# Four-block trunk: hybrid attention, dense MLP, state-space, mixture of experts

A Trainium2 kernel in Tile, and a series of changes to it. Each change is traced through the code, then its result is given.

The kernel keeps 256 tokens by 1024 channels in `x` and takes them through the stages `hyb`, `dense`, `ssm` and `moe`. `load` streams weights into the `raw` ring, and `split` cuts the projection weights into F32R high and low parts, which `mm3` multiplies with three matmuls into PSUM, whose banks have the tags `pa`, `pb` and `pc`. ScalarE and VectorE take results out of PSUM and compute activations, softmaxes and norms. In the hybrid stage seven Python generators are advanced step by step from a string of letters, which fixes the code order of their instructions. Data dependencies and slot releases order the engines, and each stage opens its own SBUF pools.

## The inputs

The reference program's inputs, by name, type and shape:

~~~text
x: float32 [1, 256, 1024]
c: float32 [1, 1024]
hyb_norm: float32 [1, 1024]
hyb_mod_w: float32 [1, 1024, 3072]
hyb_mod_b: float32 [1, 3072]
hyb_w_in: float32 [1, 1024, 2856]
gla_gk_up: float32 [1, 16, 256]
gla_gk_bias: float32 [1, 256]
gla_out_norm: float32 [1, 128]
nsa_cmp_pe: float32 [1, 2, 32, 64]
nsa_cmp_w1: float32 [1, 2, 2048, 256]
nsa_cmp_w2: float32 [1, 2, 256, 64]
hyb_w_out: float32 [1, 1024, 1024]
dense_norm: float32 [1, 1024]
dense_mod_w: float32 [1, 1024, 3072]
dense_mod_b: float32 [1, 3072]
dense_w_gu: float32 [1, 1024, 5632]
dense_w_down: float32 [1, 2816, 1024]
ssm_norm: float32 [1, 1024]
ssm_mod_w: float32 [1, 1024, 3072]
ssm_mod_b: float32 [1, 3072]
ssm_w_in: float32 [1, 1024, 5152]
ssm_conv_w: float32 [1, 4, 3072]
ssm_conv_b: float32 [1, 3072]
ssm_dt_bias: float32 [1, 32]
ssm_a_log: float32 [1, 32]
ssm_d: float32 [1, 32]
ssm_gate_norm: float32 [1, 2048]
ssm_w_out: float32 [1, 2048, 1024]
moe_norm: float32 [1, 1024]
moe_mod_w: float32 [1, 1024, 3072]
moe_mod_b: float32 [1, 3072]
moe_router: float32 [1, 1024, 8]
moe_w_gu: float32 [1, 8, 1024, 7168]
moe_w_down: float32 [1, 8, 3584, 1024]
final_norm: float32 [1024]
~~~

## The kernel

This version passes the check below. Parts that the changes do not touch are left out, as marked.

~~~python
from contextlib import ExitStack
import numpy as np
import concourse.bass as bass
import concourse.tile as tile
from concourse import mybir
from concourse._compat import with_exitstack
F32 = mybir.dt.float32
BF16 = mybir.dt.bfloat16
F32R = mybir.dt.float32r
I32 = mybir.dt.int32
AF = mybir.ActivationFunctionType
OP = mybir.AluOpType
AX = mybir.AxisListType
D, T, KD = 1024, 256, 8
EPS = 1e-6
NEG = -1e30
FD = 2816
FE = 3584
NE = 8
NCH = FE // 512
MODS = ("hyb", "dense", "ssm", "moe")
_PC, _pc_w = {}, 0
# ... lines 23 to 33 left out
_CS_EARLY = _CS["gmask"][0]
def _consts():
    i = np.arange(128)
    c = np.zeros((128, _cs_w), np.float32)
    def put(n, a):
        s, w = _CS[n]
        a = np.asarray(a, np.float32)
        c[:a.shape[0], s:s + w] = a.reshape(a.shape[0], w)
# ... lines 42 to 45 left out
    put("iota", np.tile(i, (128, 1)))
    e = np.arange(8)
    put("eprev", np.tile((e[None, :] < e[:, None]).reshape(1, 64), (128, 1)))
# ... lines 49 to 74 left out
def _layout(v):
# ... lines 76 to 78 left out
    def cols(a):
        return a.reshape(-1, 128).T
    def ktile(w, n):
        return w.reshape(w.shape[0] // 128, 128, -1, n).transpose(2, 1, 0, 3)
    def chans(w):
        return ktile(w, 128).reshape(-1, 2, 128, 8, 128).transpose(0, 2, 1, 3, 4)
    pc = np.zeros((128, _pc_w), np.float32)
    def put(n, a):
        s, w = _PC[n]
        pc[:a.shape[0], s:s + w] = a.reshape(a.shape[0], w)
# ... lines 89 to 108 left out
    put("gon", np.tile(f["gla_out_norm"][0], (128, 1)))
# ... lines 110 to 139 left out
def trunk_kernel(ctx: ExitStack, tc: tile.TileContext, d: dict, out: bass.AP, stop=None):
    nc = tc.nc
    V, S, G, PE = nc.vector, nc.scalar, nc.gpsimd, nc.tensor
    PSUM = bass.MemoryType.PSUM
    act = S.activation
    cst = ctx.enter_context(tc.tile_pool(name="cst", bufs=1))
    raw_p = ctx.enter_context(tc.tile_pool(name="raw", bufs=6))
    hl_p = ctx.enter_context(tc.tile_pool(name="hl", bufs=4))
    sm = ctx.enter_context(tc.tile_pool(name="sm", bufs=2))
    ps_p = ctx.enter_context(tc.tile_pool(name="ps", bufs=2, space=PSUM))
    def pbank(tag):
        return ps_p.tile([128, 512], F32, name=tag, bufs=4 if tag == "pa" else 2)
    x = cst.tile([128, 2, D], F32, name="x")
    cs = cst.tile([128, _CS_EARLY], F32, name="cs")
    pc = cst.tile([128, _pc_w], F32, name="pc")
    scb = cst.tile([128, D], F32, name="scb")
# ... lines 156 to 160 left out
    def P(n):
        s, w = _PC[n]
        return pc[:, s:s + w]
    def K(n):
        s, w = _CS[n]
        return cs[:, s:s + w]
    ident = K("ident")
    rings, turn = [(raw_p, 6)], [0]
    def load(ap):
        ap = ap.rearrange("p a b c -> p (a b c)") if len(ap.shape) == 4 else ap.rearrange("p a b -> p (a b)")
        i = turn[0] % sum(n for _, n in rings)
        turn[0] += 1
        for p, n in rings:
            if i < n:
                break
            i -= n
        r = p.tile([128, 2048], F32, name="raw")
        nc.sync.dma_start(r[:, :ap.shape[1]], ap)
        return r[:, :ap.shape[1]]
    def split(r):
        n = r.shape[1]
        hi = hl_p.tile([128, 1024], F32R, name="wh")
        lo = hl_p.tile([128, 1024], F32R, name="wl")
        S.copy(hi[:, :n], r)
        V.tensor_sub(lo[:, :n], r, hi[:, :n].bitcast(F32))
        return hi[:, :n], lo[:, :n]
    def halves(ap):
        r = load(ap)
        n = r.shape[1] // 2
        for j in range(2):
            yield split(r[:, j * n:(j + 1) * n])
    def by_k(w, n):
        return [t.rearrange("p (k n) -> p k n", k=n) for t in w]
    def mm3(ps, a, b, start, stop, **kw):
        PE.matmul(ps, a[0], b[0], start=start, stop=False, **kw)
        PE.matmul(ps, a[0], b[1], start=False, stop=False, **kw)
        PE.matmul(ps, a[1], b[0], start=False, stop=stop, **kw)
    scT = cst.tile([128, 8], F32, name="scT")
    act(scT, P("cT"), AF.Silu)
    silu_c = act(scb, scb, AF.Silu)
    macc = {m: cst.tile([128, 24], F32, name="mac_" + m) for m in MODS}
    junk_p = ctx.enter_context(tc.tile_pool(name="junk", bufs=1))
    def mod_load(m, j0, j1):
        for j in range(j0, j1):
            r = load(d[m + "_mod"][j])
            for q in range(2):
                jk = junk_p.tile([128, D], BF16, name="junk")
                V.scalar_tensor_tensor(jk, r[:, q * D:(q + 1) * D], 1.0, scb, op0=OP.mult, op1=OP.mult,
                                       accum_out=macc[m][:, 2 * j + q:2 * j + q + 1])
    def mod_cols(m, ks=(0, KD)):
        k0, k1 = 2 * ks[0], 2 * ks[1]
        sh, sc = macc[m][:, k0:k1:2], macc[m][:, k0 + 1:k1:2]
        V.tensor_add(macc[m][:, k0:k1], macc[m][:, k0:k1], P(m + "_b")[:, k0:k1])
        V.scalar_tensor_tensor(sc, sc, 1.0, P(m + "_nw")[:, ks[0]:ks[1]], op0=OP.add, op1=OP.mult)
        return sc, sh
    def mod_gate(m):
        g = cst.tile([128, D], F32, name="gate")
        V.tensor_add(macc[m][:, 16:], macc[m][:, 16:], P(m + "_b")[:, 16:])
        for h in range(2):
            ps = pbank("pc")
            for q in range(4):
                k = 4 * h + q
                PE.matmul(ps[:, q * 128:(q + 1) * 128], macc[m][:, 16 + k:17 + k].to_broadcast([128, 128]), ident,
                          start=True, stop=True)
            S.copy(g[:, h * 512:(h + 1) * 512], ps)
        return g
    def rsqrt_(v, shape, pool=None):
        y = (pool or sm).tile(shape, F32, name="rsy")
        t = (pool or sm).tile(shape, F32, name="rst")
        act(t, v, AF.Ln)
        act(y, t, AF.Exp, scale=-0.5)
        V.tensor_mul(t, y, y)
        V.scalar_tensor_tensor(t, t, -0.5, v, op0=OP.mult, op1=OP.mult)
        V.scalar_tensor_tensor(y, t, 1.5, y, op0=OP.add, op1=OP.mult)
        return y
    def exp_ln_after(ins):
        with tc.issue_after(ins.ins):
            S.preload_act_table_set("natural_log_exp_and_others")
    exp_ln_after(silu_c)
    xss = cst.tile([128, 4], F32, name="xss")
    def x_square(b, hf):
        jk = junk_p.tile([128, D], BF16, name="junk")
        act(jk[:, :512], x[:, b, hf * 512:(hf + 1) * 512], AF.Square, accum_out=xss[:, 2 * b + hf:2 * b + hf + 1])
    def x_rstd(b):
        v = sm.tile([128, 1], F32, name="xv")
        V.tensor_add(v, xss[:, 2 * b:2 * b + 1], xss[:, 2 * b + 1:2 * b + 2])
        V.tensor_scalar(v, v, 1.0 / D, EPS, op0=OP.mult, op1=OP.add)
        return rsqrt_(v, [128, 1])
    act_p = ctx.enter_context(tc.tile_pool(name="act", bufs=1))
    def hpair():
        return (act_p.tile([128, KD, T], F32R, name="hh"), act_p.tile([128, KD, T], F32R, name="hl"))
    def split_act(hi, lo, ps, A=None, B=None):
        n = ps.shape[-1]
        if A is None:
            S.copy(hi, ps)
            V.tensor_sub(lo, ps, hi.bitcast(F32))
            return
        act(hi, ps, AF.Identity, bias=B, scale=A)
        f = sm.tile([128, T], F32, name="hf")
        V.tensor_scalar(f[:, :n], ps, A, B, op0=OP.mult, op1=OP.add)
        V.tensor_sub(lo, f[:, :n], hi.bitcast(F32))
    def x_diag(b, y):
        dg = sm.tile([128, 128], F32, name="dg")
        V.tensor_scalar(dg, ident, y, None, op0=OP.mult)
        return dg
    def norm_T(dg, sink):
        for k in range(KD):
            if k % 2 == 0:
                ps = pbank("pb" if k % 4 else "pc")
            o_ = (k % 2) * T
            for b in range(2):
                PE.matmul(ps[:, o_ + b * 128:o_ + (b + 1) * 128], x[:, b, k * 128:(k + 1) * 128], dg[b],
                          start=True, stop=True)
            sink(k, ps[:, o_:o_ + T])
    def norm_h(m, dg):
        A, B = mod_cols(m)
        h = hpair()
        norm_T(dg, lambda k, ps: split_act(h[0][:, k], h[1][:, k], ps, A[:, k:k + 1], B[:, k:k + 1]))
        return h
    def proj_ch(h, w, ps, m=128):
        w3 = by_k(w, KD)
        for k in range(KD):
            mm3(ps, [t[:, k] for t in w3], [h[0][:, k], h[1][:, k]], k == 0, k == KD - 1)
    def proj_pair(h, ap):
        ps = pbank("pb")
        for j, w in enumerate(halves(ap)):
            proj_ch(h, w, ps[:, j * T:(j + 1) * T])
        return ps
    def proj_first(h, aps):
        ws = [by_k(w, KD) for ap in aps for w in halves(ap)]
        pss = [pbank("pa") for _ in range(4)]
        for k in range(KD):
            for w, ps in zip(ws, pss):
                mm3(ps[:, :T], [t[:, k] for t in w], [h[0][:, k], h[1][:, k]], k == 0, k == KD - 1)
        return pss
    def out_proj(act1, w, pa, first, last, banks=range(4)):
        for i in banks:
            b, hf = divmod(i, 2)
            mm3(pa[i], [t[:, b * 128:(b + 1) * 128] for t in act1],
                [t[:, hf * 512:hf * 512 + 512] for t in w], first, last)
    def out_last(acts, ws, pa, gate, first=False):
        dg = []
        for i in range(4):
# ... lines 304 to 306 left out
            t = sm.tile([128, 512], F32, name="res", bufs=1)
# ... lines 308 to 315 left out
    def resets(pool, p, n, c, name="resets"):
        t = pool.tile([p, n], BF16, name=name)
        G.memset(t, 1.0)
        G.memset(t.rearrange("p (a b) -> p a b", b=c)[:, :, 0:1], 0.0)
        return t
    def neg_softplus(pool, xt, shape, names=("sp_e", "sp_l", "sp_t")):
        e = pool.tile(shape, F32, name=names[0])
        l = pool.tile(shape, F32, name=names[1])
        V.scalar_tensor_tensor(l, xt, -1.0, xt, op0=OP.mult, op1=OP.min)
        act(e, l, AF.Exp)
        act(l, e, AF.Ln, bias=1.0)
        t = pool.tile(shape, F32, name=names[2])
        V.tensor_scalar(t, e, 1.0, -1.0, op0=OP.add, op1=OP.add)
        V.tensor_sub(e, e, t)
        V.tensor_add(l, l, e)
        return l
    def dump():
        for b in range(2):
            nc.sync.dma_start(out[0, b * 128:(b + 1) * 128], x[:, b])
# ... lines 335 to 340 left out
    with ExitStack() as hx:
        hp = hx.enter_context(tc.tile_pool(name="hyb", bufs=1))
        hw = hx.enter_context(tc.tile_pool(name="hybw", bufs=2))
        hc = hp.tile([128, _cs_w - _CS_EARLY], F32, name="hc")
        nc.sync.dma_start(hc, d["cs"][:, _CS_EARLY:])
        def KH(n):
            s, w = _CS[n]
            return hc[:, s - _CS_EARLY:s - _CS_EARLY + w]
        xnT = [hp.tile([128, 4, T], F32, name=n) for n in ("mbh", "mbl")]
        def keep(k, ps):
            if k % 2:
                S.copy(xnT[k // 4][:, k % 4], ps)
            else:
                V.tensor_copy(xnT[k // 4][:, k % 4], ps)
# ... lines 355 to 357 left out
        for k in range(KD):
            mod_load("hyb", k, k + 1)
            A, B = mod_cols("hyb", (k, k + 1))
# ... lines 361 to 370 left out
        cmpT = hp.tile([128, 2, T], F32, name="cmpT")
        kT = hp.tile([128, 2, T], F32, name="kT")
        qbT = hp.tile([128, 4, T], F32, name="qbT")
        qa = hp.tile([128, 2, T], F32, name="qa")
        ka = hp.tile([128, 2, T], F32, name="ka")
# ... lines 376 to 381 left out
        vtok = hp.tile([128, 2, 256], F32, name="vtok")
        sig = hp.tile([128, 2, 24], F32, name="sig")
        lrT = hp.tile([16, T], F32, name="lrT")
        va = hp.tile([128, 2, 512], F32, name="va")
        ra = hp.tile([128, 2, 512], F32, name="ra")
        def chan(c):
            ps = pbank("pa")
            for j, w in enumerate(halves(d["w_ch"][c])):
                proj_ch(h, w, ps[:, j * T:(j + 1) * T])
            t, sc = dsts[c]
            act(f2(t), ps, AF.Copy, scale=sc)
        def toks(src, done, extra=0):
            pt = [pbank("pa") for _ in range(2)]
            pe = pbank("pa") if extra else None
            for i in range(2):
                for j, w in enumerate(halves(src[i])):
                    w3 = by_k(w, 2)
                    m = w3[0].shape[2] - extra
                    for q in range(2):
                        k = 4 * i + 2 * j + q
                        for b in range(2):
                            mm3(pt[b][:, :m], [t[:, k, b * 128:(b + 1) * 128] for t in h],
                                [t[:, q, :m] for t in w3], k == 0, k == KD - 1)
                        if extra:
                            mm3(pe[:extra, :T], [t[:, q, m:] for t in w3], [t[:, k] for t in h],
                                k == 0, k == KD - 1)
                yield
            done(pt, pe)
        def sm_done(pt, pe):
            for b in range(2):
                S.copy(vtok[:, b], pt[b][:, :256])
                act(sig[:, b], pt[b][:, 256:280], AF.Exp, scale=-1.0)
            V.tensor_scalar(sig, sig, 1.0, None, op0=OP.add)
            V.reciprocal(sig, sig)
            S.copy(lrT, pe[:16, :T])
# ... lines 417 to 422 left out
        kcT = hp.tile([128, 15], F32, name="kcT")
        vcb = hp.tile([128, 4, 128], F32, name="vcb")
        dup = KH("dup").rearrange("p (g m) -> p g m", g=2)
        cw2 = P("cw2").rearrange("p (a t n) -> p a t n", a=2, t=2)
        blk = hp.tile([128, 16, 2, 16], F32, name="blk")
        G.memset(blk, 0.0)
        def compress(a):
            w1 = [load(d["cw1"][a, e]).rearrange("p (j n) -> p j n", j=8) for e in range(2)]
            pd = pbank("pc")
            for g in range(2):
                PE.matmul(pd[:, g * T:(g + 1) * T], dup[:, g], cmpT[:, a], start=True, stop=True)
                sh = hw.tile([128, T], F32, name="sh")
                S.copy(sh[:64], pd[:64, g * T:(g + 1) * T])
                S.copy(sh[64:, 0:T - 1], pd[64:, g * T + 1:(g + 1) * T])
                for e in range(2):
                    win = sh[:, 16 * e:16 * e + 240].rearrange("p (n s) -> p s n", s=16)
                    pe2 = P("pe")[:, 16 * a + 8 * e:16 * a + 8 * e + 8]
                    V.tensor_add(blk[:, 8 * e:8 * e + 8, g, :15], win[:, 0:16:2],
                                 pe2[:, :, None].to_broadcast([128, 8, 15]))
            yield
            ph = pbank("pc")
            for j in range(16):
                q = 32 * (j % 4)
                PE.matmul(ph[q:q + 32, :256], blk[:, j].rearrange("p g n -> p (g n)"), w1[j // 8][:, j % 8],
                          start=j < 4, stop=j >= 12)
            part = hw.tile([128, 256], F32, name="sh")
            S.copy(part, ph[:, :256])
            pz = pbank("pc")
            for t in range(2):
                PE.matmul(pz[:, t * 32:(t + 1) * 32], part[:, t * 128:(t + 1) * 128], KH("sel32"),
                          start=True, stop=True)
            xs = hw.tile([128, 64], F32, name="gx")
            u = hw.tile([128, 64], F32, name="gu")
            V.tensor_copy(xs, pz[:, :64])
            V.tensor_mul(u, xs, xs)
            V.tensor_scalar(u, u, 0.044715, 1.0, op0=OP.mult, op1=OP.add)
            V.tensor_mul(u, u, xs)
            act(u, u, AF.Exp, scale=-2.0 * (2.0 / np.pi) ** 0.5)
            V.tensor_scalar(u, u, 1.0, None, op0=OP.add)
            V.reciprocal(u, u)
            V.tensor_mul(xs, xs, u)
            yield
            hid = xs.rearrange("p (t g n) -> p t g n", t=2, g=2)[:, :, :, :15]
            pk = pbank("pc")
            if a == 0:
                for g in range(2):
                    for t in range(2):
                        PE.matmul(pk[g * 64:(g + 1) * 64, :15], cw2[:, 0, t], hid[:, t, g], start=t == 0, stop=t == 1)
                V.tensor_copy(kcT, pk[:, :15])
            else:
                vc = hw.tile([128, 128], F32, name="vc", bufs=1)
                for g in range(2):
                    for t in range(2):
                        PE.matmul(pk[:15, g * 64:(g + 1) * 64], hid[:, t, g], cw2[:, 1, t], start=t == 0, stop=t == 1)
                V.tensor_copy(vc[:15], pk[:15, :128])
                pv = pbank("pc")
                PE.matmul(pv[:, :128], KH("sel16")[:15], vc[:15], start=True, stop=True)
                V.tensor_mul(vcb, KH("bmask").rearrange("p (r m) -> p r m", r=4),
                             pv[:, None, :128].to_broadcast([128, 4, 128]))
            yield
        cpT = hp.tile([128, T], F32, name="cpT")
        def cmp_branch():
            pcs = [pbank("pc")[:, :128].rearrange("p (q r n) -> p q r n", q=2, r=4) for g in range(2)]
            for q in range(2):
                for r in range(4):
                    for g in range(2):
                        PE.matmul(pcs[g][:, q, r, :15], qbT[g * 64:(g + 1) * 64, r, q * 128:(q + 1) * 128],
                                  kcT[g * 64:(g + 1) * 64], start=True, stop=True)
            cp = hp.tile([128, 16, 16], F32, name="cp")
            q2 = lambda t: t.rearrange("p (q h) n -> p q h n", q=2)
            V.memset(cp, 0.0)
            for g in range(2):
                V.tensor_add(q2(cp)[:, :, 4 * g:4 * g + 4, :15], pcs[g][:, :, :, :15],
                             q2(KH("cbias").rearrange("p (q n) -> p q n", q=16))[:, :, 4 * g:4 * g + 4, :15])
            cm = hp.tile([128, 16], F32, name="cm")
            V.tensor_reduce(cm, cp[:, :, :15], axis=AX.X, op=OP.max)
            V.tensor_scalar(cm, cm, -1e29, None, op0=OP.max)
            V.tensor_sub(cp[:, :, :15], cp[:, :, :15], cm[:, :, None].to_broadcast([128, 16, 15]))
            act(cp[:, :, :15], cp[:, :, :15], AF.Exp)
            yield
            V.tensor_reduce(cm, cp[:, :, :15], axis=AX.X, op=OP.add)
            V.tensor_scalar(cm, cm, 1e-20, None, op0=OP.max)
            V.reciprocal(cm, cm)
            V.tensor_mul(cm.rearrange("p (q h) -> p q h", q=2), cm.rearrange("p (q h) -> p q h", q=2),
                         sig.rearrange("p q (h j) -> p q h j", j=3)[:, :, :, 0])
            V.tensor_mul(cp[:, :, :15], cp[:, :, :15], cm[:, :, None].to_broadcast([128, 16, 15]))
            pct = pbank("pc")
            for q in range(2):
                PE.transpose(pct[:, q * 128:(q + 1) * 128], cp[:, 8 * q:8 * q + 8].rearrange("p h n -> p (h n)"),
                             ident)
            S.copy(cpT, pct[:, :T])
        dist = [KH("dist0"), KH("dist")]
        def scores(hd):
            g, r = divmod(hd, 4)
            slope = 2.0 ** -(hd + 1.0)
            pr = [hw.tile([128, 2, 128 * (q + 1)], F32, name=f"pr{q}") for q in range(2)]
            nm = hw.tile([128, 2, 2], F32, name="nm")
            sd = hw.tile([128, 2, 2], F32, name="sd")
            for q in range(2):
                n = 128 * (q + 1)
                pss = pbank("pb")[:, :2 * n].rearrange("p (a n) -> p a n", a=2)
                PE.matmul(pss, qbT[g * 64:(g + 1) * 64, r, q * 128:(q + 1) * 128],
                          kT[g * 64:(g + 1) * 64, :, :n], start=True, stop=True)
                V.scalar_tensor_tensor(pr[q], dist[q][:, None, :].to_broadcast([128, 2, n]), -slope, pss,
                                       op0=OP.mult, op1=OP.subtract)
                V.tensor_reduce(nm[:, q], pr[q], axis=AX.X, op=OP.min)
                for a in range(2):
                    act(pr[q][:, a], pr[q][:, a], AF.Exp, bias=nm[:, q, a:a + 1], scale=-1.0,
                        accum_out=sd[:, q, a:a + 1])
            V.reciprocal(sd, sd)
            return pr, sd
        def values(hd, prsd, po):
            pr, sd = prsd
            g, r = divmod(hd, 4)
            V.tensor_mul(sd, sd, sig[:, :, hd * 3 + 1:hd * 3 + 3])
            for q in range(2):
                for a in range(2):
                    act(pr[q][:, a], pr[q][:, a], AF.Copy, scale=sd[:, q, a:a + 1])
            for a in range(2):
                pt = pbank("pc")
                PE.transpose(pt[:, :128], pr[0][:, a], ident)
                PE.transpose(pt[:, 128:256], pr[1][:, a, :128], ident)
                PE.transpose(pt[:, 256:384], pr[1][:, a, 128:], ident)
                tT = hw.tile([128, 384], F32, name="tT")
                S.copy(tT, pt[:, :384])
                v = vtok.rearrange("p b (a m) -> p b a m", a=2)[:, :, a, g * 64:(g + 1) * 64]
                PE.matmul(po[g * 64:(g + 1) * 64, :T], v[:, 0], tT[:, :T], start=a == 0, stop=False,
                          skip_group_check=True)
                PE.matmul(po[g * 64:(g + 1) * 64, 128:T], v[:, 1], tT[:, T:], start=False, stop=False,
                          skip_group_check=True)
        def heads():
            order = [g * 4 + r for r in range(4) for g in range(2)]
            pr = scores(order[0])
            yield
            po, done = None, None
            def finish(r, po):
                PE.matmul(po[:, :T], vcb[:, r], cpT, start=False, stop=True, skip_group_check=True)
                split_act(mb[0][:, r], mb[1][:, r], po[:, :T])
            for i, hd in enumerate(order):
                nxt = scores(order[i + 1]) if i < 7 else None
                if i % 2 == 0:
                    po = pbank("pa")
                values(hd, pr, po)
                pr = nxt
                if i % 2:
                    if done:
                        finish(*done)
                    done = hd % 4, po
                yield
            finish(*done)
        ma = []
        def gla():
            pg = pbank("pb")
            for t in range(2):
                PE.matmul(pg[:, t * T:(t + 1) * T], P("gkup")[:16, t * 128:(t + 1) * 128], lrT, start=True, stop=True)
            gx = hw.tile([128, 512], F32, name="glx", bufs=1)
            for t in range(2):
                act(gx[:, t * T:(t + 1) * T], pg[:, t * T:(t + 1) * T], AF.Identity, bias=P("gkb")[:, t:t + 1])
            l = neg_softplus(hp, gx, [128, 512])
            yield
            V.scalar_tensor_tensor(gx, gx, 0.0, l, op0=OP.min, op1=OP.subtract)
            cum = hp.tile([128, 8, 64], F32, name="sp_t")
            V.tensor_tensor_scan(f2(cum), resets(hp, 128, 512, 64), gx, 0.0, op0=OP.mult, op1=OP.add)
            eb = hp.tile([128, 2, T], F32, name="eb")
            ex = hp.tile([128, 512], F32, name="sp_e")
            act(f2(eb), f2(cum), AF.Exp, scale=1.0 / 16)
            act(ex, f2(cum), AF.Exp, scale=-1.0 / 16)
            en = hp.tile([128, 8, 64], F32, name="sp_l")
            V.tensor_sub(en, cum[:, :, 63:64].to_broadcast([128, 8, 64]), cum)
            act(en, en, AF.Exp, scale=1.0 / 16)
            yield
            ke = en.rearrange("p a b -> p (a b)").rearrange("p (t n) -> p t n", t=2)
            V.tensor_mul(f2(ke), f2(ka), f2(ke))
            V.tensor_mul(f2(ka), f2(ka), ex)
            V.tensor_mul(qa, qa, eb)
            pkt = pbank("pb")
            for b in range(2):
                for t in range(2):
                    PE.transpose(pkt[:, (2 * b + t) * 128:(2 * b + t + 1) * 128], ke[:, t, b * 128:(b + 1) * 128],
                                 ident)
            kt = hp.tile([128, 2, 2, 128], F32, name="kt")
            S.copy(kt.rearrange("p b t n -> p (b t n)"), pkt)
            yield
            st = [None] + [hp.tile([128, 2, 128], F32, name=f"st{n}") for n in range(1, 4)]
            for n in range(3):
                pr_ = slice((n % 2) * 64, (n % 2) * 64 + 64)
                pkv = pbank("pb")
                for t in range(2):
                    PE.matmul(pkv[:, t * 256:(t + 1) * 256], kt[pr_, n // 2, t],
                              va[pr_, n // 2, t * 256:(t + 1) * 256], start=True, stop=True)
                for t in range(2):
                    for p in range(2):
                        pp = slice(64 * p, 64 * p + 64)
                        src = pkv[pp, t * 256 + p * 128:t * 256 + (p + 1) * 128]
                        if n == 0:
                            V.tensor_copy(st[1][pp, t], src)
                        else:
                            V.scalar_tensor_tensor(st[n + 1][pp, t], st[n][pp, t], eb[pp, t, 64 * n + 63:64 * n + 64],
                                                   src, op0=OP.mult, op1=OP.add)
                yield
            gm = KH("gmask").bitcast(I32)
            gss = hp.tile([128, 8], F32, name="gss")
            og = ra.rearrange("p b (h v) -> p b h v", h=4)
            for b in range(2):
                bs = slice(b * 128, (b + 1) * 128)
                at = hw.tile([128, 2, 2, 128], F32, name="at", bufs=1)
                G.memset(at, 0.0)
                pat = [pbank("pb")[:, :256].rearrange("p (t n) -> p t n", t=2) for _ in range(2)]
                for t in range(2):
                    for p in range(2):
                        pp = slice(64 * p, 64 * p + 64)
                        PE.matmul(pat[p][:, t], ka[pp, t, bs], qa[pp, t, bs], start=True, stop=True)
                pos = []
                for p in range(2):
                    pp = slice(64 * p, 64 * p + 64)
                    V.copy_predicated(at[:, p], gm[:, None, :].to_broadcast([128, 2, 128]), pat[p])
                    po = pbank("pc")[:, :256].rearrange("p (t n) -> p t n", t=2)
                    pos.append(po)
                    for t in range(2):
                        hd = 2 * t + p
                        PE.matmul(po[:, t], at[:, p, t], va[:, b, hd * 128:(hd + 1) * 128], start=True, stop=False,
                                  skip_group_check=True)
                        for n in range(max(1, 2 * b), 2 * b + 2):
                            oo = slice((n % 2) * 64, (n % 2) * 64 + 64)
                            PE.matmul(po[oo, t], qa[pp, t, n * 64:(n + 1) * 64], st[n][pp, t], start=False,
                                      stop=False, skip_group_check=True)
                        jk = junk_p.tile([128, D], BF16, name="junk")
                        act(jk[:, :128], po[:, t], AF.Square, accum_out=gss[:, 4 * b + hd:4 * b + hd + 1])
                yield
                gb = gss[:, 4 * b:4 * b + 4]
                V.tensor_scalar(gb, gb, 1.0 / 128, EPS, op0=OP.mult, op1=OP.add)
                gy = rsqrt_(gb, [128, 4])
                for hd in range(4):
                    V.scalar_tensor_tensor(og[:, b, hd], pos[hd % 2][:, hd // 2], gy[:, hd:hd + 1],
                                           ra[:, b, hd * 128:(hd + 1) * 128], op0=OP.mult, op1=OP.mult)
                yield
            ma.extend(hpair())
            for hd in range(4):
                pt_ = pbank("pb")
                for b in range(2):
                    PE.transpose(pt_[:, b * 128:(b + 1) * 128], og[:, b, hd], ident)
                split_act(ma[0][:, hd], ma[1][:, hd], pt_[:, :T])
                yield
        gate = cst.tile([128, D], F32, name="gate")
        def mods():
            for m, c in [("hyb", 4), ("hyb", 5)] + [("dense", c) for c in range(4)]:
                ps = pbank("pa")
                for e in range(2):
                    r = load(d[m + "_modT"][c, e])
                    for q in range(4):
                        k = 4 * e + q
                        PE.matmul(ps[32 * q:32 * q + 32], scT[:, k:k + 1].to_broadcast([128, 32]),
                                  r[:, q * 512:(q + 1) * 512], start=e == 0, stop=e == 1)
                part = hw.tile([128, 512], F32, name="part", bufs=1)
                S.copy(part, ps)
                pz = pbank("pc")
                one = KH("sel32")[:, 0:1]
                if c < 4:
                    for t in range(4):
                        PE.matmul(pz[:, t:t + 1], part[:, t * 128:(t + 1) * 128], one, start=True, stop=True)
                    V.tensor_copy(macc[m][:, 4 * c:4 * c + 4], pz[:, :4])
                else:
                    PE.matmul(pz, one.to_broadcast([128, 128]), part, start=True, stop=False, skip_group_check=True)
                    for t in range(4):
                        k = 4 * c + t
                        PE.matmul(pz[:, t * 128:(t + 1) * 128], P(m + "_b")[:, k:k + 1].to_broadcast([128, 128]),
                                  ident, start=False, stop=True, skip_group_check=True)
                    S.copy(gate[:, (c - 4) * 512:(c - 3) * 512], pz)
                yield
        mb = [hp.tile([128, 4, T], F32R, name=n) for n in ("mbh", "mbl")]
        steps = dict(s=toks(d["w_sm"], sm_done, 16), k=compress(0), u=compress(1), b=cmp_branch(), h=heads(),
                     g=gla(), m=mods())
        for st_ in "k h s m s k s u h g m 0 u k g m h u 1 m b h b g m h g m h g m h g m h g m h g m h g m h g m".split():
            if st_.isdigit():
                chan(int(st_))
            else:
                next(steps[st_], None)
        for st_ in "hgm":
            for _ in steps[st_]:
                pass
        pa = [pbank("pa") for _ in range(4)]
        for i in (2, 3):
            for j, w in enumerate(halves(d["w_out"][i])):
                k = 2 * i + j
                out_proj((mb[0][:, k - 4], mb[1][:, k - 4]), w, pa, k == 4, False)
        ws = [w for i in range(2) for w in halves(d["w_out"][i])]
        dgs = out_last([(ma[0][:, k], ma[1][:, k]) for k in range(4)], ws, pa, gate)
        dgs = [g[1] for g in dgs]
    if stop == "hyb":
        return dump()
    rings.append((ctx.enter_context(tc.tile_pool(name="raw2", bufs=2)), 2))
    h = norm_h("dense", dgs)
    with ExitStack() as dx:
        dp = dx.enter_context(tc.tile_pool(name="dns", bufs=3))
        last = [None]
        def swiglu(g, u):
            sg = dp.tile([128, T], F32, name="sg")
            last[0] = act(sg, g, AF.Silu)
            a = dp.tile([128, T], F32, name="a")
            V.tensor_mul(a, sg, u)
            ah = dp.tile([128, T], F32R, name="ah", bufs=6)
            al = dp.tile([128, T], F32R, name="al", bufs=6)
            S.copy(ah, a)
            V.tensor_sub(al, a, ah.bitcast(F32))
            return ah, al
        def gate_up(f):
            ps = proj_pair(h, d["d_gu"][f])
            return swiglu(ps[:, :T], ps[:, T:])
        pss = proj_first(h, [d["d_gu"][0], d["d_gu"][1]])
        acts = [swiglu(pss[2 * f][:, :T], pss[2 * f + 1][:, :T]) for f in range(2)]
        acts += [gate_up(2), gate_up(3)]
        pa = [pbank("pa") for _ in range(4)]
        for j in range(9):
            for q, w in enumerate(halves(d["d_dn"][j])):
                out_proj(acts[2 * j + q], w, pa, j == 0 and q == 0, False)
            for f in (2 * j + 4, 2 * j + 5):
                if f < 22:
                    acts.append(gate_up(f))
            if j < 2:
                mod_load("dense", 8 + 2 * j, 10 + 2 * j)
            else:
                mod_load("ssm", 2 * j - 4, 2 * j - 2) if j < 8 else mod_load("moe", 0, 4)
        exp_ln_after(last[0])
        gate = mod_gate("dense")
        ws = [w for j in (9, 10) for w in halves(d["d_dn"][j])]
        dgs = [g[1] for g in out_last(acts[18:], ws, pa, gate)]
    if stop == "dense":
        return dump()
    h = norm_h("ssm", dgs)
    gate = mod_gate("ssm")
    with ExitStack() as sx:
        sp = sx.enter_context(tc.tile_pool(name="ssm", bufs=1))
        sw = sx.enter_context(tc.tile_pool(name="ssmw", bufs=2))
        pdt = pbank("pb")
        proj_ch(h, split(load(d["s_dt"])), pdt[:32, :T], 32)
        dx_ = sw.tile([32, T], F32, name="sq")
        act(dx_, pdt[:32, :T], AF.Identity, bias=P("dtb")[:32])
        l = neg_softplus(sw, dx_, [32, T], ("fo", "fo", "seg"))
        dtv = sw.tile([32, T], F32, name="sq")
        V.scalar_tensor_tensor(dtv, dx_, 0.0, l, op0=OP.max, op1=OP.add)
        ea = sp.tile([32, 1], F32, name="ea")
        act(ea, P("alog")[:32], AF.Exp)
        V.tensor_scalar(dx_, dtv, ea, -1.0, op0=OP.mult, op1=OP.mult)
        cum = sp.tile([32, T], F32, name="cum")
        V.tensor_tensor_scan(cum, resets(sw, 32, T, 128, "seg"), dx_, 0.0, op0=OP.mult, op1=OP.add)
        dtd = sw.tile([32, 128], F32, name="ms", bufs=1)
        act(dtd, cum[:, :128], AF.Exp, bias=cum[:, 127:128], scale=-1.0)
        V.tensor_mul(dtd, dtd, dtv[:, :128])
        pk = pbank("pc")
        for i, s in enumerate((dtv[:, :128], dtv[:, 128:], cum[:, :128], cum[:, 128:], dtd)):
            PE.transpose(pk[:, 32 * i:32 * i + 32], s, ident[:32, :32])
        tk = sp.tile([128, 5, 32], F32, name="tk")
        S.copy(tk.rearrange("p a h -> p (a h)"), pk[:, :160])
        cw = P("cw").rearrange("p (c k) -> p c k", k=4)
        def conv(acc, ps, c):
            act(acc, ps, AF.Identity, bias=P("cb")[:, c:c + 1], scale=cw[:, c, 3:4])
            for i in (1, 2, 3):
                V.scalar_tensor_tensor(acc[:, i:], ps[:, :T - i], cw[:, c, 3 - i:4 - i], acc[:, i:],
                                       op0=OP.mult, op1=OP.add)
        parts = {}
        def s_proj(g):
            xbc = sw.tile([128, 6, T], F32, name="xbc")
            zs = sw.tile([128, 4, T], F32, name="zs", bufs=1)
            parts[g] = xbc, zs
            cs_ = (16 + g, 20 + g, 4 * g, 4 * g + 1, 4 * g + 2, 4 * g + 3)
            for i in range(3):
                if g == 0 and i < 2:
                    if i == 0:
                        pss = proj_first(h, [d["s_in"][0], d["s_in"][1]])
                    pq = [pss[2 * i][:, :T], pss[2 * i + 1][:, :T]]
                else:
                    ps = pbank("pa")
                    for j, w in enumerate(halves(d["s_in"][5 * g + i])):
                        proj_ch(h, w, ps[:, j * T:(j + 1) * T])
                    pq = [ps[:, :T], ps[:, T:]]
# ... lines 798 to 801 left out
            for i in range(2):
                ps = pbank("pa")
                pz.append(ps)
                for j, w in enumerate(halves(d["s_in"][5 * g + 3 + i])):
                    proj_ch(h, w, ps[:, j * T:(j + 1) * T])
                if i == 1:
# ... lines 808 to 813 left out
        def s_core(g):
# ... lines 815 to 819 left out
            cbm = sw.tile([128, 3, 128], F32, name="cbm", bufs=1)
            V.tensor_mul(cbm[:, 0], pcb[:, :128], tri)
            V.tensor_mul(cbm[:, 1], pcb[:, T:T + 128], tri)
            S.copy(cbm[:, 2], pcb[:, 128:T])
            xd = sw.tile([128, 3, 512], F32, name="xd", bufs=1)
            def x_tok(c):
                px = pbank("pc")
                for j in range(4):
                    PE.transpose(px[:, j * 128:(j + 1) * 128], xT[:, j, c * 128:(c + 1) * 128], ident)
                for o_, i in ((c, c),) + (((2, 4),) if c == 0 else ()):
                    V.tensor_mul(xd[:, o_].rearrange("p (h n) -> p h n", h=8),
                                 px.rearrange("p (h n) -> p h n", h=8),
                                 tk[:, i, 8 * g:8 * g + 8, None].to_broadcast([128, 8, 64]))
            def cums(j):
                pcu = pbank("pb")
                for e in range(2):
                    hh = 8 * g + 2 * j + e
                    PE.matmul(pcu[:, e * T:(e + 1) * T], ident[:32, hh:hh + 1].to_broadcast([32, 128]), cum,
                              start=True, stop=True)
                return pcu
# ... lines 840 to 844 left out
            for j in range(4):
                h0 = 8 * g + 2 * j
                sg = sw.tile([128, 2, 2, 128], F32, name="seg")
# ... lines 848 to 851 left out
                fo = sw.tile([128, 2, 128], F32, name="fo")
# ... lines 853 to 870 left out
            for j in range(4):
                sq = sw.tile([128, T], F32, name="sq")
                act(sq, y[:, j], AF.Square)
                PE.matmul(pms[:, :T], K("ones"), sq, start=j == 0, stop=j == 3)
            ms = sw.tile([128, T], F32, name="ms", bufs=1)
# ... lines 876 to 878 left out
            if g < 3:
                yh = sw.tile([128, 4, T], F32R, name="yh", bufs=3)
                yl = sw.tile([128, 4, T], F32R, name="yl", bufs=3)
# ... lines 882 to 908 left out
    with ExitStack() as mx:
        mp = mx.enter_context(tc.tile_pool(name="moe", bufs=1))
        mw = mx.enter_context(tc.tile_pool(name="moew", bufs=2))
        A, B = mod_cols("moe")
        gate = mod_gate("moe")
        xnh = mp.tile([128, 2, D], F32R, name="xnh")
        xnl = mp.tile([128, 2, D], F32R, name="xnl")
        acc = mp.tile([128, 2, D], F32, name="acc")
        hT = mw.tile([128, KD, T], F32, name="gh", bufs=1)
        def to_hT(k, ps):
            if k % 2:
                V.tensor_scalar(hT[:, k], ps, A[:, k:k + 1], B[:, k:k + 1], op0=OP.mult, op1=OP.add)
            else:
                act(hT[:, k], ps, AF.Identity, bias=B[:, k:k + 1], scale=A[:, k:k + 1])
# ... lines 923 to 933 left out
        L = mp.tile([128, 2, 8], F32, name="L")
        V.tensor_copy(L, plg3)
        c1 = mw.tile([128, 2, 8, 8], F32, name="sg")
        c2 = mw.tile([128, 2, 8, 8], F32, name="sg")
# ... lines 938 to 944 left out
        rk = mp.tile([128, 2, 8], F32, name="rk")
        V.tensor_reduce(rk, c1, axis=AX.X, op=OP.add)
        f0 = mp.tile([128, 2, 8], F32, name="f0")
        f1 = mp.tile([128, 2, 8], F32, name="f1")
        V.tensor_scalar(f0, rk, 0.0, None, op0=OP.is_equal)
        V.tensor_scalar(f1, rk, 1.0, None, op0=OP.is_equal)
        v0 = mp.tile([128, 4, 2], F32, name="v0")
        tm = mp.tile([128, 2, 8], F32, name="tm")
# ... lines 953 to 960 left out
        ge = mp.tile([128, 2, 8], F32, name="ge")
        mk = mp.tile([128, 2, 8], F32, name="mk")
# ... lines 963 to 972 left out
        po_ = mp.tile([128, 2, 8], F32, name="po_")
        V.tensor_copy(po_.rearrange("p b e -> p (b e)"), pp[:, :16])
        mxc = mp.tile([128, 1], F32, name="mxc")
        V.tensor_reduce(mxc, pp[:, 16:24], axis=AX.X, op=OP.max)
        mxi = mp.tile([128, 1], I32, name="mxi")
        V.tensor_copy(mxi, mxc)
        gs = mp.tile([128, 8], F32, name="gs")
        iota = K("iota")
        def gather(pr):
            sl = mw.tile([128, 2, 2, 128], F32R, name="sl", bufs=1)
# ... lines 983 to 986 left out
            if pr % 2:
                gh = mw.tile([128, KD, 256], F32R, name="gh", bufs=1)
                gl = mw.tile([128, KD, 256], F32R, name="gl", bufs=1)
# ... lines 990 to 1003 left out
            stT = mw.tile([128, 2, 2, 128], F32R, name="stT")
# ... lines 1005 to 1012 left out
        def gate_up(e, c, hg):
# ... lines 1014 to 1023 left out
            sg = mw.tile([128, 512], F32, name="sg")
# ... lines 1025 to 1029 left out
        def down(e, c, a, py):
# ... lines 1031 to 1033 left out
            ah = mw.tile([128, 512], F32R, name="ah")
            al = mw.tile([128, 512], F32R, name="al")
# ... lines 1036 to 1043 left out
        def scatter(e, py, stT):
            for n in range(2):
                ns = slice(n * 512, (n + 1) * 512)
                yh = mw.tile([128, 512], F32R, name="yh", bufs=1)
                yl = mw.tile([128, 512], F32R, name="yl", bufs=1)
# ... lines 1049 to 1076 left out
        with tc.If(nmax > 128):
            with tc.For_i(0, NE, 1) as e:
                s2 = mp.tile([128, 2, 128], F32, name="s2")
# ... lines 1080 to 1082 left out
                gx = mw.tile([128, KD, 128], F32, name="gh", bufs=1)
# ... lines 1084 to 1093 left out
                s2t = mw.tile([128, 2, 128], F32, name="s2t", bufs=1)
# ... lines 1095 to 1100 left out
                for c in range(NCH):
# ... lines 1102 to 1108 left out
                    sg = mw.tile([128, 512], F32, name="sg")
# ... lines 1110 to 1114 left out
                    at = mw.tile([128, 512], F32, name="sg")
# ... lines 1116 to 1123 left out
                for n in range(2):
                    ns = slice(n * 512, (n + 1) * 512)
                    yo = mw.tile([128, 512], F32, name="sg")
# ... lines 1127 to 1147 left out
def kernel(**inputs):
# ... lines 1149 to 1152 left out
    aps = {k: nc.dram_tensor(f"in_{k}_dram", a.shape, mybir.dt.from_np(a.dtype), kind="ExternalInput").ap()
           for k, a in arrays.items()}
    out = nc.dram_tensor("out_0_dram", (1, T, D), F32, kind="ExternalOutput").ap()
# ... lines 1156 to 1160 left out
~~~

## The check

Each version is built for the chip and then run in the instruction-level simulator with its race detector on. The run must end, and the outputs must be finite and agree with the reference within bounds. A version can fail by a data race (a PSUM bank conflict among them), a semaphore race, a deadlock, NaN or inf, wrong values, a read of memory that it has not written, or a refusal by the build. The simulator fills memory that was never written with NaN and refuses most reads of bytes that still belong to an earlier tile. Tile gives a tile its slot at its first write; tiles of one tag take their slots in the order in which the code first writes them, while other ready work may be reordered; a deadlock over slots is found when the kernel is built.

## Change 1, to the kernel above

~~~diff
--- before.py
+++ after.py
@@ -692,7 +692,7 @@
         mb = [hp.tile([128, 4, T], F32R, name=n) for n in ("mbh", "mbl")]
         steps = dict(s=toks(d["w_sm"], sm_done, 16), k=compress(0), u=compress(1), b=cmp_branch(), h=heads(),
                      g=gla(), m=mods())
-        for st_ in "k h s m s k s u h g m 0 u k g m h u 1 m b h b g m h g m h g m h g m h g m h g m h g m h g m".split():
+        for st_ in "k h s m s u s k h g m 0 u k g m h u 1 m b h b g m h g m h g m h g m h g m h g m h g m h g m".split():
             if st_.isdigit():
                 chan(int(st_))
             else:
@@ -700,6 +700,7 @@
         for st_ in "hgm":
             for _ in steps[st_]:
                 pass
+        gate = mod_gate("hyb")
         pa = [pbank("pa") for _ in range(4)]
         for i in (2, 3):
             for j, w in enumerate(halves(d["w_out"][i])):
~~~

The change runs the first step of `compress(1)` before the second step of `compress(0)`, and assigns `gate` from `mod_gate("hyb")` once the interleaved steps are drained. Two things are to be checked: whether `blk` still holds the values of `compress(0)` when that generator's `ph` matmuls read it, and whether columns 16 to 23 of `macc["hyb"]` are written before `mod_gate` reads them.

`blk` is one tile that both `compress` generators share. The first step of `compress(0)` fills it, and its second step reads `blk[:, j]` in the `ph` matmuls. The new string runs `k h s m s u s k`, so the `tensor_add` of `compress(1)` overwrites all sixteen blocks, columns `:15`, before that second `k`. The matmuls then combine `cw1[0]` with the windows of `cmpT[:, 1]`. That is a fault, but its numbers are finite and would show only when the outputs are compared.

`mod_gate("hyb")` begins with `V.tensor_add(macc[m][:, 16:], macc[m][:, 16:], P(m + "_b")[:, 16:])`. The loop over `KD` calls `mod_load("hyb", k, k + 1)` for k from 0 to 7 and fills columns `2 * j + q`, which are 0 to 15. In `mods` the entries `("hyb", 4)` and `("hyb", 5)` fail `c < 4`, so their sums go to `gate` through `S.copy` and not to `macc`. Columns 16 to 23 of `mac_hyb` hold no written value when the add reads them, and the run stops there, ahead of any comparison.

Verdict: it reads memory that it has not written, or goes out of bounds.

Result: the version read memory that it had not written, or went out of bounds.

~~~text
RuntimeError: Attempt to read data for sbuf tensor mac_hyb_82 (id: 11) accessed memory that's uninitialized
~~~

## Change 2, to the kernel above

~~~diff
--- before.py
+++ after.py
@@ -692,7 +692,7 @@
         mb = [hp.tile([128, 4, T], F32R, name=n) for n in ("mbh", "mbl")]
         steps = dict(s=toks(d["w_sm"], sm_done, 16), k=compress(0), u=compress(1), b=cmp_branch(), h=heads(),
                      g=gla(), m=mods())
-        for st_ in "k h s m s k s u h g m 0 u k g m h u 1 m b h b g m h g m h g m h g m h g m h g m h g m h g m".split():
+        for st_ in "k s m s k s h u m g 0 u k g m u 1 h m b b g m h g m g h g m g h g g g g g g g".split():
             if st_.isdigit():
                 chan(int(st_))
             else:
~~~

The change reorders the interleaved steps of the hybrid stage, starting `heads` after `toks` and leaving its last steps to the drain loop. Two things are to be checked: whether `vcb` and `cpT` are written before the first `finish` reads them, and whether every step that asks for a `pc` bank while `gla` holds two in `pos` can be served without a circular wait.

`compress(1)` writes `vcb` in its third step, and the third `u` stands before the second `h`. `cmp_branch` has one `yield`, so its second `b` reaches `S.copy(cpT, pct[:, :T])`; that `b` stands before the third `h`. `heads` first calls `finish` at i = 3, after `done` was set at i = 1, and i = 3 is the fifth `h`. Both operands are written by then.

`gla` yields six times before the `at` loop, so `pos` takes both `pc` banks in the seventh `g` and is read in the eighth. The sixth and last working `m` stands before the fifth `g`, and `compress` and `cmp_branch` have ended. The seventh and eighth `g` stand together, so no other step lies between. The eighth `g` needs `gss`, the `sm` tiles of `rsqrt_` and `ra`; it asks for no PSUM bank and reads nothing that `values` writes. Its four `scalar_tensor_tensor` calls can go ahead and free the banks. The ninth and tenth `g` stand together, so the second `pos` is crossed by no other step.

Verdict: it passes the check.

Result: the version passed the check.

## Change 3, to the kernel above

~~~diff
--- before.py
+++ after.py
@@ -673,7 +673,7 @@
                         k = 4 * e + q
                         PE.matmul(ps[32 * q:32 * q + 32], scT[:, k:k + 1].to_broadcast([128, 32]),
                                   r[:, q * 512:(q + 1) * 512], start=e == 0, stop=e == 1)
-                part = hw.tile([128, 512], F32, name="part", bufs=1)
+                part = hw.tile([128, 512], F32, name="at", bufs=1)
                 S.copy(part, ps)
                 pz = pbank("pc")
                 one = KH("sel32")[:, 0:1]
~~~

The change gives the `part` tile of `mods` the tag `at`, so that it shares one `hw` slot with the `at` tile of `gla`. Two things are to be checked: whether the slot can pass between the two generators without a circular wait through the `pc` banks, and whether the `G.memset` of `at` comes after the last matmul that reads `part`.

`mods` has six iterations, one per `m`, and each writes one `part`. The sixth `m` follows the fourth `g`; the later `m` letters do no work. `gla` yields six times before it makes `at`, so its two `at` tiles come in the seventh and ninth `g`. The tag is thus first written by six `part` tiles and then by two `at` tiles. A `part` is freed by matmuls into `pz`, which needs a `pc` bank. The `pc` tiles that the generators ask for up to there, `pd`, `ph`, `pz`, `pk`, `pv`, `pcs`, `pct` and `pt`, are each read out within their own step, and none needs the `at` tile of `gla`. `pos` takes its banks only after the last `part`, so no `part` waits on it.

The first write of `at` is `G.memset(at, 0.0)`, and the slot is handed over there. It must wait for every accessor of the sixth `part`, whose last readers are the four matmuls on `part[:, t * 128:(t + 1) * 128]`. Both tiles are 512 F32 values per partition with `bufs=1`, so the slot size is unchanged.

Verdict: it passes the check.

Result: the version passed the check.
